# A change to a kernel

A Trainium2 kernel in raw Bass for eight cores. Each change is traced through the code before it is run; then its result is given, and at the end why.

## The inputs

From the reference program:

~~~python
D_MODEL = 2048
BATCH = 1
SEQ = 8192
DEPTH = 1
DEC_BATCH = 128
DEC_SEQ = 8
PAST_LEN = 8192
HEAD_DIM = 64
N_Q_HEADS = 16
N_KV_HEADS = 4
GROUP = N_Q_HEADS // N_KV_HEADS
ATTN_WIDTH = N_Q_HEADS * HEAD_DIM
KV_WIDTH = N_KV_HEADS * HEAD_DIM
WINDOW = 128
BLOCK = 128
CONV_CH = D_MODEL // 2
CONV_WIDTH = 31
D_FF = 256 * (-(-8 * D_MODEL // (3 * 256)))
ROPE_THETA = 10000.0
LN_EPS = 1e-5
ALPHA = (2 * DEPTH) ** 0.25
BETA = (8 * DEPTH) ** -0.25
ATTN_SCALE = HEAD_DIM ** -0.5
NEG = -1e30
N_IN = ATTN_WIDTH + 2 * KV_WIDTH + 2 * CONV_CH + 2 * D_MODEL
SPLITS = tuple(np.cumsum([ATTN_WIDTH, KV_WIDTH, KV_WIDTH, CONV_CH, CONV_CH, D_MODEL]).tolist())
def setup_inputs(seed: int = 0) -> dict:
    key = jax.random.key(seed)
    ks = jax.random.split(key, 26)
    nbuf = min(WINDOW, PAST_LEN)
    f32 = jnp.float32
    def nrm(k, shape, scale):
        return jax.random.normal(k, shape, f32) * scale
    return {
        "x_prompt": nrm(ks[0], (BATCH, SEQ, D_MODEL), 1.0),
        "x_sample": nrm(ks[1], (DEC_BATCH, DEC_SEQ, D_MODEL), 1.0),
        "c_prompt": nrm(ks[2], (BATCH, D_MODEL), 1.0),
        "c_sample": nrm(ks[3], (DEC_BATCH, D_MODEL), 1.0),
        "cache_k_win": nrm(ks[4], (DEPTH, DEC_BATCH, nbuf, N_KV_HEADS, HEAD_DIM), 1.0),
        "cache_v_win": nrm(ks[5], (DEPTH, DEC_BATCH, nbuf, N_KV_HEADS, HEAD_DIM), 1.0),
        "state_conv": nrm(ks[6], (DEPTH, DEC_BATCH, CONV_WIDTH - 1, CONV_CH), 0.5),
        "w_ada": nrm(ks[7], (DEPTH, D_MODEL, 6 * D_MODEL), 0.5 * D_MODEL ** -0.5),
        "b_ada": nrm(ks[8], (DEPTH, 6 * D_MODEL), 0.1),
        "w_in": nrm(ks[9], (DEPTH, D_MODEL, N_IN), D_MODEL ** -0.5),
        "attn_sinks": nrm(ks[10], (DEPTH, N_Q_HEADS), 0.5),
        "w_dw": nrm(ks[11], (DEPTH, CONV_WIDTH, CONV_CH), CONV_WIDTH ** -0.5),
        "b_dw": nrm(ks[12], (DEPTH, CONV_CH), 0.01),
        "cn_gain": 1.0 + nrm(ks[13], (DEPTH, CONV_CH), 0.01),
        "cn_bias": nrm(ks[14], (DEPTH, CONV_CH), 0.01),
        "w_br_attn": nrm(ks[15], (DEPTH, ATTN_WIDTH, D_MODEL), BETA * ATTN_WIDTH ** -0.5),
        "w_br_conv": nrm(ks[16], (DEPTH, CONV_CH, D_MODEL), BETA * CONV_CH ** -0.5),
        "w_out": nrm(ks[17], (DEPTH, D_MODEL, D_MODEL), BETA * D_MODEL ** -0.5),
        "ln1_gain": 1.0 + nrm(ks[18], (DEPTH, D_MODEL), 0.01),
        "ln1_bias": nrm(ks[19], (DEPTH, D_MODEL), 0.01),
        "w_ffn_gate": nrm(ks[20], (DEPTH, D_MODEL, D_FF), D_MODEL ** -0.5),
        "w_ffn_up": nrm(ks[21], (DEPTH, D_MODEL, D_FF), D_MODEL ** -0.5),
        "w_ffn_down": nrm(ks[22], (DEPTH, D_FF, D_MODEL), BETA * D_FF ** -0.5),
        "ln2_gain": 1.0 + nrm(ks[23], (DEPTH, D_MODEL), 0.01),
        "ln2_bias": nrm(ks[24], (DEPTH, D_MODEL), 0.01),
    }
~~~

## The kernel

This version passes the check below. Parts that the changes do not touch are left out, as marked.

~~~python
import numpy as np
from contextlib import ExitStack
import concourse.bass as bass
import concourse.mybir as mybir
from concourse.bass_utils import run_bass_kernel_spmd
F32 = mybir.dt.float32
BF16 = mybir.dt.bfloat16
AF = mybir.ActivationFunctionType
ALU = mybir.AluOpType
AX = mybir.AxisListType
D = 2048
NCORE = 8
ALPHA = 2.0 ** 0.25
EPS = 1e-5
# ... lines 15 to 21 stand in the diff
FT = [(0, 16), (16, 32), (32, 44)]
TILES = [8, 0, 1, 2, 3, 4, 5, 6, 7]
ALL = (0, 1, 2, 3, 4, 5, 6, 7)
ATT = [("s", n, 0) for n in range(4)] + [("p", b, i) for b in range(8) for i in range(4)]
NU = len(ATT)
def start_order():
    out, t = [], 0
    for k in range(16):
        out.append(("ada", k % 2, k // 2))
        while t < 10 and (t + 1) * 16 <= (k + 1) * 10:
# ... lines 32 to 49 stand in the diff
        out.append(("br", j))
        if j + 3 < 16:
            out.append(("gate", j + 3))
    return out
def ffn_units(th):
    lo, hi = FT[th]
    if th == 1:
        return [(j, c) for j in range(lo, hi) for c in range(3)]
    if th == 2:
        return [(j, c) for j in range(lo, hi - 2) for c in range(3)] + [(j, c) for c in range(3) for j in (hi - 2, hi - 1)]
    return [(0, 0), (0, 1), "T7", (1, 0), (1, 1), "T8", (0, 2), (1, 2)] + [(j, c) for j in range(2, hi) for c in range(3)]
# ... lines 61 to 67 stand in the diff
            out.append(("gate", j))
        elif j % 2 == 0:
# ... lines 70 to 78 left out
class Flag:
    def __init__(self, sem, at):
        self.sem, self.at, self.n = sem, at, 0
    def up(self, ins, key=None):
        ins.then_inc(self.sem, 1)
        self.n += 1
        if key is not None:
            self.at[key] = self.n
    def note(self, key):
        self.at[key] = self.n
class Landed:
    def __init__(self, sem, at):
        self.sem, self.at, self.n = sem, at, 0
    def up(self, ins, key=None):
        ins.then_inc(self.sem, 16)
        self.n += 16
        if key is not None:
            self.at[key] = self.n
    def note(self, key):
        self.at[key] = self.n
class Lane:
    def __init__(self, e, flag, final):
        self.e, self.flag, self.final, self.seen = e, flag, final, {}
    def wait_ge(self, flag, key):
        value = flag.at[key] if self.final else flag.at.get(key, 0)
        if value > self.seen.get(id(flag), 0):
            self.seen[id(flag)] = value
            self.e.wait_ge(flag.sem, value)
# ... lines 107 to 109 left out
    def go(self, ins, key=None):
        self.flag.up(ins, key)
    def step(self, ins, key=None):
        if self.flag.n > 0:
            ins._wait_ge(self.flag.sem, self.flag.n)
        self.flag.up(ins, key)
def emit(nc, at, bank, final):
    def din(name, shape):
        return nc.dram_tensor(name, list(shape), F32, kind="ExternalInput").ap()
    def dout(name, shape):
        return nc.dram_tensor(name, list(shape), F32, kind="ExternalOutput").ap()
    def dtmp(name, shape):
        return nc.dram_tensor(name, list(shape), F32, kind="Internal").ap()
# ... lines 123 to 129 stand in the diff
    stconv = din("stconv", [16, 30, 1024])
    w1 = din("w1", [14, 128, 4096])
    wgt = din("wgt", [16, 128, 4096])
    wbr = din("wbr", [8, 128, 4096])
    wo = din("wo", [8, 128, 4096])
# ... lines 135 to 142 stand in the diff
    lngb = din("lngb", [4, D])
    ropec = din("ropec", [128, 1280])
    ropes = din("ropes", [128, 1280])
    flagd = din("flagd", [128, 1])
    identd = din("identd", [128, 128])
# ... lines 148 to 157 left out
    modD = dtmp("modD", [2, 17, D])
    x1D = dtmp("x1D", [9, 128, D])
    with ExitStack() as st:
        def flag(name):
            return Flag(st.enter_context(nc.semaphore(name)), at.setdefault(name, {}))
        def landed(name):
            return Landed(st.enter_context(nc.semaphore(name)), at.setdefault(name, {}))
        def place(name, shape, dt, off):
            return nc.alloc_sbuf_tensor_at(name, list(shape), dt, offset=off)
        pe_done, act_done, dve_done = flag("pe_done"), flag("act_done"), flag("dve_done")
        ring_in = [landed(f"ring{i}_in") for i in range(NRING)]
        wo_in = {k: landed(f"wo{k}_in") for k in (0, 1, 2, 4, 5)}
        dx_in, du_in, dv_in = landed("dx_in"), landed("du_in"), landed("dv_in")
# ... lines 171 to 186 stand in the diff
        QO = UT + 40960
        GLU = QO + 18432
# ... lines 189 to 195 stand in the diff
        YO = UT + 126976
        RING = YO + 36864
        cur = [M0]
        def small(name, shape, dt=F32):
            size = int(np.prod(shape[1:])) * (4 if dt == F32 else 2)
            t = place(name, shape, dt, cur[0])
            cur[0] += -(-size // 32) * 32
            assert cur[0] <= TAB
            return t
        identb = small("identb", [128, 128], BF16)
        onesf = small("onesf", [128, 128])
        csT = small("csT", [128, 16, 17], BF16)
# ... lines 208 to 214 stand in the diff
        nsink = small("nsink", [128, 5, 4])
        flg = small("flg", [128, 1])
# ... lines 217 to 219 left out
        rstd0 = small("rstd0", [128, 2])
        nmr0 = small("nmr0", [128, 2])
# ... lines 222 to 229 stand in the diff
        uT = place("uT", [128, 16, 1280], BF16, UT)
        qT = place("qT", [128, 8, 1152], BF16, QO)
# ... lines 232 to 238 stand in the diff
        ysq = place("ysq", [128, 3, 384], F32, RO + 4608)
# ... lines 240 to 242 left out
        diag = place("diag", [128, 31, 128], BF16, DG)
# ... lines 244 to 246 left out
        P = [place(f"P{i}", [128, 4, 256], BF16, TM + 2048 * i) for i in range(2)]
        PT = place("PT", [128, 4, 2, 128], BF16, TM + 4096)
        Ob = place("Ob", [128, 256], BF16, TM + 6144)
# ... lines 250 to 252 left out
        xs = [place(f"xs{i}", [128, D], F32, YO + 8192 * i) for i in range(2)]
# ... lines 254 to 261 stand in the diff
        convT = place("convT", [128, 8, 1152], BF16, GLU)
# ... lines 263 to 286 left out
        def pool_program(e):
# ... lines 288 to 318 left out
            for key in ORDER:
# ... lines 320 to 331 left out
                if key == ("glu", 0):
                    mask_in.up(e.dma_start(out=mk[:], in_=maskd.rearrange("p (k c) -> p k c", c=256)))
# ... lines 334 to 342 stand in the diff
                    pool.wait_ge(act_done, ("convT", 2, 7))
                    for k in range(3):
                        wo_in[k].up(e.dma_start(out=woR[k][:], in_=wo[k]), "all")
                if key == ("gu", 36):
                    pool.wait_ge(pe_done, ("down", 1))
                    dx_in.up(e.dma_start(out=dxR[:], in_=w5[16]), "all")
# ... lines 349 to 355 stand in the diff
                    sp.wait_ge(xs_in[t % 2], t - 2)
                xs_in[t % 2].up(e.dma_start(out=xs[t % 2][:], in_=xin[t]), t)
                if t == 1:
                    const_in.up(e.dma_start(out=flg[:], in_=flagd))
# ... lines 360 to 372 stand in the diff
            sp.wait_ge(dve_done, "kf")
# ... lines 374 to 388 stand in the diff
            for t in range(8):
                gs_in.up(e.dma_start(out=g1s[t * 16:(t + 1) * 16, :], in_=modD[0, 1:17, :]), "all")
            sp.wait_ge(wo_in[5], "all")
            lng_in.up(e.dma_start(out=gain1[:], in_=lngb[0:1, :].broadcast_to([128, D])), "gain")
            sp.wait_ge(pe_done, ("br", 15))
            gp_in.up(e.dma_start(out=g1p[:], in_=modD[0, 0:1, :].broadcast_to([128, D])), "all")
            xres_in[1].up(e.dma_start(out=XS[1][:], in_=xin[TILES[1] + 1]), 1)
            sp.wait_ge(lng_in, "gain")
            lng_in.up(e.dma_start(out=bias1[:], in_=lngb[1:2, :].broadcast_to([128, D])), "all")
            xres_in[2].up(e.dma_start(out=XS[2][:], in_=xin[TILES[2] + 1]), 2)
            for p in range(9):
                sp.wait_ge(dve_done, ("x1", p))
                x1_out[p % 3].up(e.dma_start(out=x1D[TILES[p]], in_=XS[p % 3][:]), p)
                if p + 3 < 9:
                    sp.wait_ge(act_done, ("z1", p))
                    sp.wait_ge(x1_out[p % 3], p)
                    xres_in[p % 3].up(e.dma_start(out=XS[p % 3][:], in_=xin[TILES[p + 3] + 1]), p + 3)
            sp.wait_ge(act_done, ("z1", 8))
            sp.wait_ge(pe_done, ("T1", 8))
            for k in range(3):
                sp.wait_ge(x1_out[k], 6 + k)
            sp.wait_ge(pe_done, ("gu", 4))
# ... lines 411 to 413 left out
            for t in range(9):
                sp.wait_ge(pe_done, ("gu", 5 + t))
                xr_in[t].up(e.dma_start(out=XR[:, t, :], in_=x1D[t]), "all")
            sp.wait_ge(pe_done, ("gu", 20))
# ... lines 418 to 420 left out
            sp.wait_ge(pe_done, ("gu", 43))
            sp.wait_ge(ring_in[SLOT[("dl", 5)] % NRING], SLOT[("dl", 5)])
# ... lines 423 to 435 left out
        def pe_program(e):
            pe = Lane(e, pe_done, final)
            cursor, holder = {}, {}
            def take(u, among=ALL):
# ... lines 440 to 442 left out
                if b in holder:
                    for reader in (act_done, dve_done):
                        if ("free", holder[b]) in reader.at:
                            pe.wait_ge(reader, ("free", holder[b]))
# ... lines 447 to 455 left out
            def slot(*key):
                n = SLOT[key]
                pe.wait_ge(ring_in[n % NRING], n)
                return ring[n % NRING]
            def release(*key):
                pe_done.note(("ring", SLOT[key]))
            def group(out, pairs, u=None):
                for i, (lhsT, rhs) in enumerate(pairs):
                    ins = e.matmul(out, lhsT=lhsT, rhs=rhs, start=(i == 0), stop=(i == len(pairs) - 1))
                if u is not None:
                    pe_done.up(ins, u)
            def ada_cols(v, b, among):
                r = slot("ada", v, b)[:].rearrange("p (k c) -> p k c", c=256)
                u = ("ada", v, b)
                p = ps[take(u, among)]
                for jj in range(2):
                    for kc in range(16):
# ... lines 473 to 484 stand in the diff
                    pv = ps[b][:].bitcast(BF16).rearrange("p (k c) -> p k c", c=128)
                    for k8 in range(8):
                        kc = half * 8 + k8
                        ins = e.transpose(out=pv[:, k8, :], in_=ztile[:, kc * 128:(kc + 1) * 128], identity=identb[:])
                    pe_done.up(ins, (*u, half))
                pe_done.note(u)
            pe.wait_ge(ident_in, "ident")
            pe.wait_ge(act_done, "silu")
            for item in start_order():
                if item[0] == "ada":
                    ada_cols(item[1], item[2], ALL)
                else:
                    pe.wait_ge(act_done, ("z", item[1]))
                    turn(("T0", item[1]), zt0[item[1] % 2])
            def proj(name, i, chunks, ws):
                r = slot(name, i) if i is not None else slot(name)
                rv = r[:].rearrange("p (k c) -> p k c", c=256)
                for c, (lo, hi) in enumerate(chunks):
                    for w in ws:
                        u = (name, i, c, w)
                        p = ps[take(u)]
                        for kc in range(16):
                            pe.wait_ge(dve_done, ("u", kc))
# ... lines 508 to 548 left out
            def turn_p(n):
                u = ("PT", n)
                pv = ps[take(u, (4,))][:].bitcast(BF16).rearrange("p (h k q) -> p h k q", h=4, k=2)
                pe.wait_ge(act_done, ("exp", n))
                for h in range(4):
                    for kt in range(2):
                        ins = e.transpose(out=pv[:, h, kt, :], in_=P[n % 2][:, h, kt * 128:(kt + 1) * 128], identity=identb[:])
                pe_done.up(ins, u)
            def values(n):
                kind, b, i = ATT[n]
                u = ("O", n)
                p = ps[take(u, (5,))]
                pe.wait_ge(act_done, ("free", ("PT", n)))
# ... lines 562 to 575 stand in the diff
                u = ("OT", n)
                pv = ps[take(u, (5,))][:].bitcast(BF16)
                if kind == "p":
                    for gp in range(2):
                        ins = e.transpose(out=pv[:, gp * 128:(gp + 1) * 128], in_=Ob[:, gp * 128:(gp + 1) * 128], identity=identb[:])
# ... lines 581 to 585 left out
            def conv(i8, c, h):
                u = ("conv", i8, c)
                if h == 0:
                    p = ps[take(u, (6, 7))]
                else:
                    p = ps[bank[u]]
                pe.wait_ge(dve_done, ("diag", i8, h))
                npc = 384 if c < 2 else 256
                c0 = CH[c][0] - 126
                for w in range(16 * h, 31 if h else 16):
                    ins = e.matmul(p[:, 0:npc], lhsT=diag[:, w, :], rhs=gluT[:, i8, c0 + w:c0 + w + npc], start=(w == 0), stop=(w == 30),
                                   skip_group_check=True)
                    if c == 2:
# ... lines 599 to 622 stand in the diff
            pe.wait_ge(dve_done, ("free", ("O", NU - 1)))
            turn_o(NU - 1)
            for kind, j in gate_order():
# ... lines 626 to 640 left out
                else:
                    r = slot("brw", j // 2)[:].rearrange("p (j k c) -> p j k c", j=2, c=128)
                    pe.wait_ge(dve_done, ("free", ("OT", NU - 1)))
                    for c in range(3):
                        for w, src in ((0, qT), (1, convT)):
                            if w == 1:
                                pe.wait_ge(act_done, ("convT", c, 7))
# ... lines 648 to 651 left out
            def turn_x1(p):
                pe.wait_ge(act_done, ("z1", p))
# ... lines 654 to 732 left out
        def act_program(e):
            act = Lane(e, act_done, final)
            def psum(u):
                act.wait_ge(pe_done, u)
                return ps[bank.get(u, 0)]
            act.wait_ge(const_in, "all")
# ... lines 739 to 765 left out
            for t in range(10):
                u = ("v", t)
# ... lines 768 to 786 stand in the diff
                    act.wait_ge(gf_out[1], 7)
                p = ps[bank.get(("conv", i8, c), 0)]
                act.go(e.activation(out=Y[:, i8, c, :], in_=p[:, 0:384], func=AF.Identity, bias=cvT[:, i8, 0:1], scale=1.0), ("free", ("conv", i8, c)))
                if k >= 2:
# ... lines 791 to 806 stand in the diff
                for w in range(2):
# ... lines 808 to 877 left out
        def dve_program(e):
            dve = Lane(e, dve_done, final)
            def psum(u):
                dve.wait_ge(pe_done, u)
# ... lines 882 to 897 stand in the diff
                dve.go(e.tensor_copy(out=uT[:, 8:16, t * 128:(t + 1) * 128], in_=p[:].bitcast(BF16).rearrange("p (k c) -> p k c", c=128)), ("free", u))
            def stat(t):
# ... lines 900 to 904 left out
                dve.wait_ge(act_done, ("root", t))
# ... lines 906 to 917 left out
            dve.wait_ge(act_done, ("free", ("T0", 9, 0)))
# ... lines 919 to 924 left out
            for i8 in range(8):
                for c, (lo, hi) in enumerate(GCH):
# ... lines 927 to 929 left out
                    dve.wait_ge(act_done, ("sgt", k))
                    if c < 2:
                        dve.go(e.tensor_tensor(out=gluT[:, i8, lo - 96:hi - 96], in0=p[:, 0:hi - lo], in1=sgt[k % 2][:, 0:hi - lo], op=ALU.mult), ("free", u))
# ... lines 933 to 938 left out
                        dve.step(e.tensor_tensor(out=gf[i8 % 2][:], in0=p[:, 0:384], in1=sgt[k % 2][:, 0:384], op=ALU.mult), ("free", u))
# ... lines 940 to 942 left out
            dve.wait_ge(rope_in, "all")
            def rope(name, i, c, lo, hi, dst_a, dst_b, fp):
# ... lines 945 to 948 left out
                dve.go(e.tensor_tensor(out=rt[1][:, 0:n], in0=pa[:, 0:n], in1=rsin[:, lo:hi], op=ALU.mult), ("free", ua))
                pb = psum(ub)
                dve.go(e.tensor_tensor(out=rt[2][:, 0:n], in0=pb[:, 0:n], in1=rsin[:, lo:hi], op=ALU.mult))
                dve.go(e.tensor_tensor(out=rt[3][:, 0:n], in0=pb[:, 0:n], in1=rcos[:, lo:hi], op=ALU.mult), ("free", ub))
                dve.step(e.tensor_tensor(out=dst_a, in0=rt[0][:, 0:n], in1=rt[2][:, 0:n], op=ALU.subtract))
                dve.go(e.tensor_tensor(out=dst_b, in0=rt[3][:, 0:n], in1=rt[1][:, 0:n], op=ALU.add), ("rope", name, i, c))
                if fp:
                    dve.go(e.tensor_tensor(out=kf[:, 0, :], in0=rt[0][:, n - 256:n], in1=rt[2][:, n - 256:n], op=ALU.subtract))
# ... lines 957 to 965 stand in the diff
                                     in_=qT[:, :, 1024:1152].rearrange("p (i a) (t s) -> p a i t s", a=2, s=16)[:, ab, :, :, :]), "qs")
# ... lines 967 to 990 stand in the diff
                pv = psum(u)[:].bitcast(BF16)
                if kind == "p":
                    dve.go(e.tensor_copy(out=qT[:, 2 * i:2 * i + 2, b * 128:(b + 1) * 128], in_=pv[:, 0:256].rearrange("p (g q) -> p g q", g=2)), ("free", u))
# ... lines 994 to 1028 stand in the diff
                if n + 1 < NU:
                    biggest(n + 1)
                if n > 0:
                    turned_o(n - 1)
                for i8, c in older:
# ... lines 1034 to 1058 stand in the diff
            dve_done.note("sums")
            turned_o(NU - 1)
            for c in range(3):
                pm = psum(("stat", c, 0))
                dve.step(e.tensor_copy(out=cm[:, c, :], in_=pm[:, 0:384]), ("free", ("stat", c, 0)))
                dve.step(e.tensor_tensor(out=cr[:, c, :], in0=cm[:, c, :], in1=cm[:, c, :], op=ALU.mult))
                pq = psum(("stat", c, 1))
                dve.step(e.tensor_tensor(out=cr[:, c, :], in0=pq[:, 0:384], in1=cr[:, c, :], op=ALU.subtract), ("free", ("stat", c, 1)))
                dve_done.note(("cvar", c))
            for c in range(3):
                dve.wait_ge(act_done, ("croot", c))
                dve.go(e.reciprocal(out=cr[:, c, :], in_=cr[:, c, :]))
                for i8 in range(8):
# ... lines 1072 to 1077 stand in the diff
                    pa = psum(ua)
                    dve.wait_ge(act_done, ("free", ("gate", j, 1, c)))
                    dve.step(e.tensor_tensor(out=tA[:], in0=pa[:, 0:384], in1=sg[j % 3][:, 0, c * 384:(c + 1) * 384], op=ALU.mult), ("free", ua))
                    pc = psum(uc)
                    dve.go(e.tensor_tensor(out=tB[:], in0=pc[:, 0:384], in1=sg[j % 3][:, 1, c * 384:(c + 1) * 384], op=ALU.mult), ("free", uc))
# ... lines 1083 to 1088 left out
                dve.step(e.tensor_tensor(out=tw[:], in0=p[:], in1=G[:, cs], op=ALU.mult), ("free", u))
# ... lines 1090 to 1100 left out
            def before1(p):
                pp = p % 2
                dve.wait_ge(act_done, ("var1", p))
                dve.wait_ge(lng_in, "all")
# ... lines 1105 to 1156 left out
                dve.go(e.tensor_tensor(out=hT[:, jj, c * 384:(c + 1) * 384], in0=p[:, 0:384], in1=(tA if k % 2 == 0 else tB)[:], op=ALU.mult), ("free", u))
# ... lines 1158 to 1176 left out
                            dve.step(e.tensor_tensor(out=tW[:], in0=p[:], in1=(g2s if t == 8 else g2p)[:, cs], op=ALU.mult), ("free", u))
# ... lines 1178 to 1208 left out
    at, bank = {}, {}
# ... lines 1210 to 1221 left out
    return np.concatenate(parts, axis=1)
# ... lines 1223 to 1227 left out
def kernel(x_prompt, x_sample, c_prompt, c_sample, cache_k_win, cache_v_win, state_conv,
# ... lines 1229 to 1240 left out
    w1 = np.stack([_tile_w(w_in0[:, cols], 256)[0] for cols in glu + [ks, np.arange(1280, 1536)] + qs])
    wgt = np.stack([_tile_w(w_in0[:, np.concatenate([3584 + np.arange(j * 128, (j + 1) * 128), 5632 + np.arange(j * 128, (j + 1) * 128)])], 256)[0]
                    for j in range(16)])
    rows = np.concatenate([((2 * gp + x) * 4 + i) * 64 + head for i in range(4) for gp in range(2) for x in range(2)])
    wba, wbc = f(w_br_attn)[0][rows], f(w_br_conv)[0]
    wbr = np.stack([_tile_units([m[:, j * 128:(j + 1) * 128] for j in (2 * p, 2 * p + 1) for m in (wba, wbc)]) for p in range(8)])
    wo = f(w_out)[0].reshape(2, 8, 128, 4, 512).transpose(3, 0, 2, 1, 4).reshape(8, 128, 4096)
    wg, wu = f(w_ffn_gate)[0], f(w_ffn_up)[0]
    w4 = np.stack([_tile_units([wg[:, j * 128:(j + 1) * 128], wu[:, j * 128:(j + 1) * 128]]) for j in range(44)])
    wd = f(w_ffn_down)[0].reshape(44, 128, D)
    w5 = np.concatenate([wd[0:32].reshape(2, 2, 8, 128, 4, 512).transpose(0, 4, 1, 3, 2, 5).reshape(16, 128, 4096),
# ... lines 1252 to 1259 stand in the diff
    sinkd = np.concatenate([sinkp, sinks], axis=1).reshape(128, 20)
    wdwd = f(w_dw)[0].reshape(31, 8, 128).transpose(2, 1, 0).reshape(128, 248)
    cvd = np.stack([f(b_dw)[0], f(cn_gain)[0], f(cn_bias)[0]]).reshape(3, 8, 128).transpose(2, 1, 0).reshape(128, 24)
    lngb = np.stack([f(ln1_gain)[0], f(ln1_bias)[0], f(ln2_gain)[0], f(ln2_bias)[0]])
    identd = np.eye(128, dtype=np.float32)
# ... lines 1265 to 1276 left out
    for c in range(NCORE):
# ... lines 1278 to 1280 left out
        ck, cv, stc = cache_k_win[0, c * 16:(c + 1) * 16], cache_v_win[0, c * 16:(c + 1) * 16], state_conv[0, c * 16:(c + 1) * 16]
        pos = np.concatenate([c * 1024 - 128 + np.arange(1152), 8192 + np.arange(128) // 16])
# ... lines 1283 to 1292 stand in the diff
    if "nc" not in _CACHE:
# ... lines 1294 to 1310 left out
    return tuple(np.ascontiguousarray(a).astype(np.float32) for a in out)
~~~

## The check

Each version is built for the chip and then run in the instruction-level simulator with its race detector on. The run must end, and the outputs must be finite and agree with the reference within bounds. A version can fail by a data race, a semaphore race, a deadlock, NaN or inf, wrong values, a read of memory that it has not written, or a refusal by the build. The simulator fills memory that was never written with NaN and refuses most reads of bytes that still belong to an earlier tile.

## Change 1, to the kernel above

~~~diff
--- before.py
+++ after.py
@@ -15,7 +15,6 @@
 NEG = -1e30
 RT2048 = 2048.0 ** 0.5
 NRING = 4
-NBSL = 5
 CH = [(128, 512), (512, 896), (896, 1280)]
 GCH = [(96, 512), (512, 896), (896, 1280)]
 KCH = [(0, 512), (512, 896), (896, 1280)]
@@ -32,18 +31,27 @@
             out.append(("T", t))
             t += 1
     return out
+CORD = (1, 2, 0, 3, 4, 5, 6, 7)
 def pieces():
-    late = [("ada", 2, b) for b in range(8)] + [("ada", v, b) for b in range(8) for v in (3, 4)] + [("ada", 5, b) for b in range(8)]
-    conv = [("conv", i8, c, h) for i8 in range(8) for c in range(3) for h in range(2)]
-    steps = [late[2 * n:2 * n + 2] for n in range(4)]
-    late = late[8:]
-    mixed = []
-    for k in range(24):
-        mixed += [conv[2 * k], conv[2 * k + 1], late[k]]
+    def rows(v):
+        out = []
+        for b in range(8):
+            out.append(("ada", v, b))
+            if b > 1 and b % 2 == 0:
+                out.append(("row", v, b // 2 - 1))
+        return out + [("row", v, 3)]
+    late = rows(2) + [("ada", v, b) for b in range(8) for v in (3, 4)] + rows(5)
+    conv = [("conv", i8, c, h) for i8 in CORD for c in range(3) for h in range(2)]
+    steps = [late[0:2], conv[0:2]]
+    late, conv = late[2:], conv[2:]
+    for n in (3, 3, 2, 2):
+        steps.append(conv[:n] + late[:2])
+        late, conv = late[2:], conv[n:]
+    nl, nc = len(late), len(conv)
     for n in range(32):
-        steps.append(mixed[72 * n // 32:72 * (n + 1) // 32])
+        steps.append(conv[nc * n // 32:nc * (n + 1) // 32] + late[nl * n // 32:nl * (n + 1) // 32])
     return steps
-PIECES = pieces()
+PRE_A, PRE_B, *PIECES = pieces()
 def gate_order():
     out = [("gate", 0), ("gate", 1), ("gate", 2)]
     for j in range(16):
@@ -61,7 +69,7 @@
 def ring_order():
     out = [("ada", v, b) for kind, v, b in [x for x in start_order() if x[0] == "ada"]]
     out += [("glu", i) for i in range(8)] + [("k",), ("v",)] + [("q", i) for i in range(4)]
-    for step in PIECES:
+    for step in [PRE_A, PRE_B] + PIECES:
         out += [p for p in step if p[0] == "ada"]
     for kind, j in gate_order():
         if kind == "gate":
@@ -123,7 +131,7 @@
     xin = din("xin", [10, 128, D])
     cT = din("cT", [128, 16 * 17])
     kcTd = din("kcTd", [128, 2 * 16 * 128])
-    vcd = din("vcd", [128, 16 * 256])
+    vcd = din("vcd", [128, 16 * 260])
     stTd = din("stTd", [128, 8, 480])
     cachek = din("cachek", [16, 128, 256])
     cachev = din("cachev", [16, 128, 256])
@@ -135,8 +143,7 @@
     w4 = din("w4", [44, 128, 4096])
     w5 = din("w5", [22, 128, 4096])
     wa = din("wa", [48, 128, 4096])
-    badaT = din("badaT", [128, 64])
-    badar = din("badar", [2, D])
+    badaT = din("badaT", [128, 96])
     sinkd = din("sinkd", [128, 20])
     wdwd = din("wdwd", [128, 8 * 31])
     cvd = din("cvd", [128, 24])
@@ -171,16 +178,16 @@
         const_in, ident_in, mask_in, rope_in = landed("const_in"), landed("ident_in"), landed("mask_in"), landed("rope_in")
         state_in, cache_in = landed("state_in"), landed("cache_in")
         xs_in = [landed(f"xs{i}_in") for i in range(2)]
-        bsl_in = [landed(f"bsl{i}_in") for i in range(NBSL)]
-        row_out = [landed(f"row{i}_out") for i in range(2)]
+        row_out = landed("row_out")
         gf_out = [landed(f"gf{i}_out") for i in range(2)]
         kv_out, copy_out, y_out = landed("kv_out"), landed("copy_out"), landed("y_out")
         xres_in = [landed(f"xres{i}_in") for i in range(3)]
         x1_out = [landed(f"x1_{i}_out") for i in range(3)]
         gs_in, gp_in, lng_in, g2_in, lng2_in = landed("gs_in"), landed("gp_in"), landed("lng_in"), landed("g2_in"), landed("lng2_in")
         xr_in = [landed(f"xr{t}_in") for t in range(9)]
-        pair = [st.enter_context(nc.psum_tensor(f"pair{i}", [128, 1024], F32)) for i in range(4)]
-        ps = [pair[i // 2][:, (i % 2) * 512:(i % 2 + 1) * 512] for i in range(8)]
+        quad = [st.enter_context(nc.psum_tensor(f"quad{i}", [128, 2048], F32)) for i in range(2)]
+        pair = [quad[i // 2][:, (i % 2) * 1024:(i % 2 + 1) * 1024] for i in range(4)]
+        ps = [quad[i // 4][:, (i % 4) * 512:(i % 4 + 1) * 512] for i in range(8)]
         M0 = 16512
         TAB = M0 + 12800
         UT = TAB + 3072
@@ -189,7 +196,7 @@
         GS = GLU + 16896
         KO = GS + 9728
         VO = KO + 5120
-        RO = VO + 5120
+        RO = VO + 5248
         DG = RO + 10240
         MO = DG + 7936
         TM = MO + 1280
@@ -208,7 +215,9 @@
         tW2 = place("tW2", [128, 1024], F32, cur[0])
         mod1 = small("mod1", [128, 2, 16, 17])
         mod2 = small("mod2", [128, 2, 16, 17])
-        bT = small("bT", [128, 4, 16])
+        mod3 = small("mod3", [128, 2, 16, 17])
+        bT = small("bT", [128, 6, 16])
+        identf = small("identf", [128, 128])
         wdwT = small("wdwT", [128, 8, 31])
         cvT = small("cvT", [128, 8, 3])
         sink = small("sink", [128, 5, 4])
@@ -222,8 +231,7 @@
         sx = small("sx", [128, 2, 6, 4])
         rs = small("rs", [128, 2, 4])
         ln = small("ln", [128, 2, 12])
-        rowsb = [small(f"rowsb{i}", [17, 256]) for i in range(2)]
-        bsl = [small(f"bsl{i}", [17, 256]) for i in range(2)] + [place(f"bsl{i}", [17, 256], F32, TAB + 1024 * (i - 2)) for i in range(2, NBSL)]
+        rowq = place("rowq", [17, 512], F32, TAB)
         tA = place("tA", [128, 384], F32, TAB)
         tB = place("tB", [128, 384], F32, TAB + 1536)
         tW = place("tW", [128, 512], F32, TAB)
@@ -232,7 +240,7 @@
         gluT = place("gluT", [128, 8, 1056], BF16, GLU)
         gs = place("gs", [128, 8, 608], BF16, GS)
         kT = place("kT", [128, 2, 1280], BF16, KO)
-        vb = place("vb", [128, 10, 256], BF16, VO)
+        vb = place("vb", [128, 10, 4, 65], BF16, VO)
         rcos = place("rcos", [128, 1280], F32, RO)
         rsin = place("rsin", [128, 1280], F32, RO + 5120)
         ysum = place("ysum", [128, 3, 384], F32, RO)
@@ -254,8 +262,8 @@
         sgt = [place(f"sgt{i}", [128, 416], F32, YO + 1664 * i) for i in range(2)]
         gf = [place(f"gf{i}", [128, 384], F32, YO + 3328 + 1536 * i) for i in range(2)]
         rt = [place(f"rt{i}", [128, 512], F32, YO + 6400 + 2048 * i) for i in range(4)]
-        kcT = place("kcT", [128, 2, 16, 128], BF16, YO + 16384)
-        vcb = place("vcb", [128, 16, 256], BF16, YO + 24576)
+        kcT = place("kcT", [128, 2, 16, 128], BF16, YO + 16256)
+        vcb = place("vcb", [128, 16, 4, 65], BF16, YO + 24448)
         msn = place("msn", [128, 16, 128], BF16, YO + 32768)
         qs = place("qs", [128, 2, 16, 32], BF16, YO)
         Y = place("Y", [128, 8, 3, 384], F32, YO)
@@ -334,9 +342,10 @@
                     mask_in.up(e.dma_start(out=msc[:], in_=mscd))
                     mask_in.up(e.dma_start(out=msn[:], in_=msnd.rearrange("p (k c) -> p k c", c=128)), "all")
                 if key == ("glu", 2):
+                    pool.wait_ge(act_done, ("z", 9))
                     cache_in.up(e.dma_start(out=kcT[:], in_=kcTd.rearrange("p (a s c) -> p a s c", a=2, s=16)))
                 if key == ("glu", 4):
-                    cache_in.up(e.dma_start(out=vcb[:], in_=vcd.rearrange("p (s c) -> p s c", c=256)), "all")
+                    cache_in.up(e.dma_start(out=vcb[:], in_=vcd.rearrange("p (s g c) -> p s g c", g=4, c=65)), "all")
                 if key == ("glu", 6):
                     state_in.up(e.dma_start(out=gs[:, :, 0:480], in_=stTd), "all")
                 if key == ("gate", 9):
@@ -349,7 +358,7 @@
         def sp_program(e):
             sp = Lane(e, None, final)
             const_in.up(e.dma_start(out=craw[:], in_=cT))
-            const_in.up(e.dma_start(out=bT[:], in_=badaT.rearrange("p (v c) -> p v c", v=4)))
+            const_in.up(e.dma_start(out=bT[:], in_=badaT.rearrange("p (v c) -> p v c", v=6)))
             for t in range(10):
                 if t >= 2:
                     sp.wait_ge(act_done, ("z", t - 2))
@@ -360,13 +369,9 @@
                     const_in.up(e.dma_start(out=wdwT[:], in_=wdwd.rearrange("p (i w) -> p i w", w=31)))
                     const_in.up(e.dma_start(out=cvT[:], in_=cvd.rearrange("p (i w) -> p i w", w=3)))
                     const_in.up(e.dma_start(out=sink[:], in_=sinkd.rearrange("p (i w) -> p i w", w=4)), "all")
+            rope_in.up(e.dma_start(out=identf[:], in_=identd))
             rope_in.up(e.dma_start(out=rcos[:], in_=ropec))
             rope_in.up(e.dma_start(out=rsin[:], in_=ropes), "all")
-            def bias_slice(k):
-                c0 = (k % 8) * 256
-                bsl_in[k % NBSL].up(e.dma_start(out=bsl[k % NBSL][:], in_=badar[k // 8:k // 8 + 1, c0:c0 + 256].broadcast_to([17, 256])), k)
-            for k in range(NBSL):
-                bias_slice(k)
             for i8 in range(8):
                 sp.wait_ge(dve_done, ("gf", i8))
                 gf_out[i8 % 2].up(e.dma_start(out=cnew[i8], in_=gf[i8 % 2][:, 226:384]), i8)
@@ -374,15 +379,11 @@
             kv_out.up(e.dma_start(out=knew, in_=kf[:]))
             sp.wait_ge(act_done, "vf")
             kv_out.up(e.dma_start(out=vnew, in_=vf[:]), "all")
-            for k in range(NBSL, 16 + NBSL):
-                sp.wait_ge(dve_done, ("row", k - NBSL))
-                c0 = ((k - NBSL) % 8) * 256
-                row_out[(k - NBSL) % 2].up(e.dma_start(out=modD[(k - NBSL) // 8, :, c0:c0 + 256], in_=rowsb[(k - NBSL) % 2][:]), k - NBSL)
-                if k < 16:
-                    sp.wait_ge(bsl_in[k % NBSL], k - NBSL)
-                    bias_slice(k)
-            for k in range(2):
-                sp.wait_ge(row_out[k], 14 + k)
+            for g in range(2):
+                for q in range(4):
+                    sp.wait_ge(dve_done, ("row", g, q))
+                    row_out.up(e.dma_start(out=modD[g, :, q * 512:(q + 1) * 512], in_=rowq[:]), (g, q))
+            sp.wait_ge(row_out, (1, 3))
             sp.wait_ge(act_done, ("convT", 2, 7))
             xres_in[0].up(e.dma_start(out=XS[0][:], in_=xin[9]), 0)
             sp.wait_ge(pe_done, ("gate", 15))
@@ -473,12 +474,14 @@
                         ins = e.matmul(p[:, jj * 32:jj * 32 + 17], lhsT=r[:, kc, jj * 128:(jj + 1) * 128], rhs=csT[:, kc, :], start=(kc == 0), stop=(kc == 15))
                 pe_done.up(ins, u)
                 release("ada", v, b)
-            def ada_rows(v, b, among):
-                r = slot("ada", v, b)[:].rearrange("p (k c) -> p k c", c=256)
-                u = ("ada", v, b)
+            def gate_row(v, q, among):
+                u = ("row", v, q)
                 p = ps[take(u, among)]
-                group(p[0:17, 0:256], [(csT[:, kc, :], r[:, kc, :]) for kc in range(16)], u)
-                release("ada", v, b)
+                for b in (2 * q, 2 * q + 1):
+                    pe.wait_ge(dve_done, ("free", ("ada", v, b)))
+                for k in range(4):
+                    ins = e.matmul(p[0:17, k * 128:(k + 1) * 128], lhsT=mod3[:, v // 4, 4 * q + k, :], rhs=identf[:], start=True, stop=True)
+                pe_done.up(ins, u)
             def turn(u, ztile):
                 for half in range(2):
                     b = take((*u, half))
@@ -562,14 +565,14 @@
                 for h in range(4):
                     if kind == "p":
                         for kt in range(2):
-                            ins = e.matmul(p[:, h * 64:(h + 1) * 64], lhsT=PT[:, h, kt, :], rhs=vb[:, b + kt, h * 64:(h + 1) * 64],
+                            ins = e.matmul(p[:, h * 65:(h + 1) * 65], lhsT=PT[:, h, kt, :], rhs=vb[:, b + kt, h, :],
                                            start=(kt == 0), stop=(kt == 1))
                     else:
                         s = 4 * b + h
                         for g in range(4):
                             row = slice(32 * g, 32 * g + 32)
-                            e.matmul(p[row, h * 64:(h + 1) * 64], lhsT=PT[:, h, 0, row], rhs=vcb[:, s, g * 64:(g + 1) * 64], start=True, stop=False)
-                            ins = e.matmul(p[row, h * 64:(h + 1) * 64], lhsT=PT[:, h, 1, row], rhs=vb[:, 9, g * 64:(g + 1) * 64], start=False, stop=True)
+                            e.matmul(p[row, h * 65:(h + 1) * 65], lhsT=PT[:, h, 0, row], rhs=vcb[:, s, g, :], start=True, stop=False)
+                            ins = e.matmul(p[row, h * 65:(h + 1) * 65], lhsT=PT[:, h, 1, row], rhs=vb[:, 9, g, :], start=False, stop=True)
                 pe_done.up(ins, u)
             def turn_o(n):
                 kind, b, i = ATT[n]
@@ -599,24 +602,29 @@
                         ins = e.matmul(p[:, 256:384], lhsT=diag[:, w, :], rhs=gs[:, i8, w * 16:w * 16 + 128], start=False, stop=(w == 30),
                                        skip_group_check=True)
                 pe_done.up(ins, (*u, h))
+            for v, b in [a[1:] for a in PRE_A]:
+                ada_cols(v, b, (4,))
+            pe.wait_ge(rope_in, "all")
             pe.wait_ge(mask_in, "all")
             pe.wait_ge(cache_in, "all")
             pe.wait_ge(state_in, "all")
             pe.wait_ge(act_done, ("v", 9))
             pe.wait_ge(dve_done, "qs")
             scores(0)
+            for i8, c, h in [a[1:] for a in PRE_B]:
+                conv(i8, c, h)
             for n in range(NU):
-                turn_p(n)
                 if n + 1 < NU:
                     scores(n + 1)
+                turn_p(n)
                 if n > 0:
                     pe.wait_ge(dve_done, ("free", ("O", n - 1)))
                     turn_o(n - 1)
                 for kind, *a in PIECES[n]:
                     if kind == "conv":
                         conv(*a)
-                    elif a[0] in (2, 5):
-                        ada_rows(*a, (4,))
+                    elif kind == "row":
+                        gate_row(*a, (4,))
                     else:
                         ada_cols(*a, (4,))
                 values(n)
@@ -768,19 +776,18 @@
                 p = psum(u)
                 if t >= 8:
                     act.go(e.activation(out=vf[:, t - 8, :], in_=p[:, 0:256], func=AF.Copy), "vf")
-                act.go(e.activation(out=vb[:, t, :], in_=p[:, 0:256], func=AF.Copy), ("free", u))
+                act.go(e.activation(out=vb[:, t, :, 0:64], in_=p[:, 0:256].rearrange("p (h d) -> p h d", h=4), func=AF.Copy), ("free", u))
                 act_done.note(("v", t))
             def exps(n):
                 m = n % 2
                 act.wait_ge(dve_done, ("negm", n))
                 for h in range(4):
                     p = ps[bank.get(("S", n, h), 0)]
-                    act.go(e.activation(out=P[m][:, h, :], in_=p[:, 0:256], func=AF.Exp, bias=sx[:, m, 1, h:h + 1], scale=0.125,
-                                        accum_out=sx[:, m, 3, h:h + 1]), ("free", ("S", n, h)))
+                    act.go(e.activation(out=P[m][:, h, :], in_=p[:, 0:256], func=AF.Exp, bias=sx[:, m, 1, h:h + 1], scale=0.125), ("free", ("S", n, h)))
                 act_done.note(("exp", n))
                 act.go(e.activation(out=sx[:, m, 4, :], in_=sx[:, m, 2, :], func=AF.Exp), ("esk", n))
             def conv(i8, c):
-                k = 3 * i8 + c
+                k = 3 * CORD.index(i8) + c
                 act.wait_ge(pe_done, ("conv", i8, c, 1))
                 if k == 0:
                     act.wait_ge(gf_out[0], 6)
@@ -791,16 +798,16 @@
                     act.wait_ge(dve_done, ("sum", k - 2))
                 act.step(e.activation(out=sq[k % 2][:], in_=Y[:, i8, c, :], func=AF.Square), ("sq", k))
             exps(0)
-            later = []
+            later = [(a[0], a[1]) for kind, *a in PRE_B if a[2] == 1]
             for n in range(NU):
                 u = ("PT", n)
                 p = psum(u)
                 act.go(e.activation(out=PT[:].rearrange("p h k q -> p (h k q)"), in_=p[:].bitcast(BF16), func=AF.Copy), ("free", u))
+                if n + 1 < NU:
+                    exps(n + 1)
                 for i8, c in later:
                     conv(i8, c)
                 later = [(a[0], a[1]) for kind, *a in PIECES[n] if kind == "conv" and a[2] == 1]
-                if n + 1 < NU:
-                    exps(n + 1)
             for i8, c in later:
                 conv(i8, c)
             def gate(j):
@@ -882,16 +889,17 @@
                 return ps[bank.get(u, 0)]
             dve.go(e.memset(onesf[:], 1.0 / 1024))
             dve.go(e.memset(eps_t[:], EPS))
+            dve.go(e.memset(vb[:, :, :, 64:65], 1.0))
             dve.wait_ge(const_in, "all")
             dve.go(e.tensor_scalar(out=bT[:, 1, :], in0=bT[:, 1, :], scalar1=1.0, scalar2=None, op0=ALU.add))
             dve.go(e.tensor_scalar(out=bT[:, 3, :], in0=bT[:, 3, :], scalar1=1.0, scalar2=None, op0=ALU.add), "bT")
             dve.go(e.tensor_scalar(out=nsink[:], in0=sink[:], scalar1=-1.0, scalar2=None, op0=ALU.mult))
             def ada_cols(v, b):
                 u = ("ada", v, b)
-                dst, src = (mod1, v) if v < 2 else (mod2, v - 3)
+                dst, src, row = {0: (mod1, 0, 0), 1: (mod1, 1, 1), 2: (mod3, 0, 4), 3: (mod2, 0, 2), 4: (mod2, 1, 3), 5: (mod3, 1, 5)}[v]
                 p = psum(u)
                 dve.go(e.tensor_tensor(out=dst[:, src, 2 * b:2 * b + 2, :], in0=p[:, 0:64].rearrange("p (j c) -> p j c", j=2)[:, :, 0:17],
-                                       in1=bT[:, 2 * (v > 1) + src, 2 * b:2 * b + 2].unsqueeze(2).to_broadcast([128, 2, 17]), op=ALU.add), ("free", u))
+                                       in1=bT[:, row, 2 * b:2 * b + 2].unsqueeze(2).to_broadcast([128, 2, 17]), op=ALU.add), ("free", u))
             def turned0(t):
                 u = ("T0", t, 1)
                 p = psum(u)
@@ -957,9 +965,21 @@
                     dve.go(e.tensor_tensor(out=kf[:, 1, :], in0=rt[3][:, n - 256:n], in1=rt[1][:, n - 256:n], op=ALU.add), "kf")
             for c, (lo, hi) in enumerate(KCH):
                 rope("k", None, c, lo, hi, kT[:, 0, lo:hi], kT[:, 1, lo:hi], c == 2)
+            def diagonal(i8, h):
+                lo, hi = (0, 16) if h == 0 else (16, 31)
+                at = CORD.index(i8)
+                if at > 0:
+                    dve.wait_ge(pe_done, ("conv", CORD[at - 1], 2, h))
+                dve.go(e.tensor_tensor(out=diag[:, lo:hi, :], in0=identb[:].unsqueeze(1).to_broadcast([128, hi - lo, 128]),
+                                       in1=wdwT[:, i8, lo:hi].unsqueeze(2).to_broadcast([128, hi - lo, 128]), op=ALU.mult), ("diag", i8, h))
             for i in range(4):
                 for c, (lo, hi) in enumerate(CH):
                     rope("q", i, c, lo, hi, qT[:, 2 * i, lo - 128:hi - 128], qT[:, 2 * i + 1, lo - 128:hi - 128], False)
+                if i == 1:
+                    dve.wait_ge(ident_in, "ident")
+                    dve.wait_ge(kv_out, "all")
+                if 1 <= i < 3:
+                    diagonal(CORD[0], i - 1)
             dve.fence()
             for ab in range(2):
                 dve.go(e.tensor_copy(out=qs[:, ab, :, :].rearrange("p s (i t) -> p i t s", i=4),
@@ -967,24 +987,21 @@
             def biggest(n):
                 m = n % 2
                 dve.wait_ge(pe_done, ("S", n))
-                for h in range(4):
-                    p = ps[bank.get(("S", n, h), 0)]
-                    dve.go(e.tensor_reduce(out=sx[:, m, 0, h:h + 1], in_=p[:, 0:256], axis=AX.X, op=ALU.max))
+                dve.go(e.tensor_reduce(out=sx[:, m, 0, :], in_=quad[0][:].rearrange("p (h c) -> p h c", h=4)[:, :, 0:256], axis=AX.X, op=ALU.max))
                 i = 4 if ATT[n][0] == "s" else ATT[n][2]
                 if n >= 2:
                     dve.wait_ge(act_done, ("esk", n - 2))
                 dve.step(e.scalar_tensor_tensor(out=sx[:, m, 1, :], in0=sx[:, m, 0, :], scalar=-0.125, in1=nsink[:, i, :], op0=ALU.mult, op1=ALU.min))
                 dve.step(e.tensor_tensor(out=sx[:, m, 2, :], in0=sx[:, m, 1, :], in1=sink[:, i, :], op=ALU.add), ("negm", n))
-            def recip(n):
+            def norm(n):
                 m = n % 2
+                u = ("O", n)
+                p = psum(u)[:, 0:260].rearrange("p (h d) -> p h d", h=4)
                 dve.wait_ge(act_done, ("esk", n))
-                dve.step(e.tensor_tensor(out=sx[:, m, 3, :], in0=sx[:, m, 3, :], in1=sx[:, m, 4, :], op=ALU.add))
+                dve.step(e.tensor_tensor(out=sx[:, m, 3, :], in0=p[:, :, 64], in1=sx[:, m, 4, :], op=ALU.add))
                 dve.step(e.reciprocal(out=sx[:, m, 5, :], in_=sx[:, m, 3, :]))
-            def norm(n):
-                u = ("O", n)
-                p = psum(u)
-                dve.step(e.tensor_tensor(out=Ob[:].rearrange("p (h d) -> p h d", h=4), in0=p[:, 0:256].rearrange("p (h d) -> p h d", h=4),
-                                         in1=sx[:, n % 2, 5, :].unsqueeze(2).to_broadcast([128, 4, 64]), op=ALU.mult), ("free", u))
+                dve.step(e.tensor_tensor(out=Ob[:].rearrange("p (h d) -> p h d", h=4), in0=p[:, :, 0:64],
+                                         in1=sx[:, m, 5, :].unsqueeze(2).to_broadcast([128, 4, 64]), op=ALU.mult), ("free", u))
             def turned_o(n):
                 kind, b, i = ATT[n]
                 u = ("OT", n)
@@ -994,35 +1011,24 @@
                 else:
                     dst = qT[:, :, 1024:1152].rearrange("p (i g) (t s) -> p g i t s", g=2, s=16)
                     src = pv[:, 0:512].rearrange("p (h g x i t) -> p h g x i t", h=4, g=2, x=2, i=4)
-                    for h in range(4):
-                        for x in range(2):
-                            half = slice(64 * x, 64 * x + 64)
-                            for g in range(2):
-                                dve.go(e.tensor_copy(out=dst[half, g, :, :, 4 * b + h], in_=src[half, h, g, x, :, :]), ("free", u))
+                    for x in range(2):
+                        half = slice(64 * x, 64 * x + 64)
+                        for g in range(2):
+                            dve.go(e.tensor_copy(out=dst[half, g, :, :, 4 * b:4 * b + 4].rearrange("p i t h -> p h i t"), in_=src[half, :, g, x, :, :]), ("free", u))
             def sums(i8, c):
-                k = 3 * i8 + c
+                k = 3 * CORD.index(i8) + c
                 dve.wait_ge(act_done, ("sq", k))
-                if i8 == 0:
+                if k < 3:
                     dve.step(e.tensor_copy(out=ysum[:, c, :], in_=Y[:, i8, c, :]))
                     dve.go(e.tensor_copy(out=ysq[:, c, :], in_=sq[k % 2][:]), ("sum", k))
                 else:
                     dve.step(e.tensor_tensor(out=ysum[:, c, :], in0=ysum[:, c, :], in1=Y[:, i8, c, :], op=ALU.add))
                     dve.go(e.tensor_tensor(out=ysq[:, c, :], in0=ysq[:, c, :], in1=sq[k % 2][:], op=ALU.add), ("sum", k))
-            def diagonal(i8, h):
-                lo, hi = (0, 16) if h == 0 else (16, 31)
-                if i8 > 0:
-                    dve.wait_ge(pe_done, ("conv", i8 - 1, 2, h))
-                dve.go(e.tensor_tensor(out=diag[:, lo:hi, :], in0=identb[:].unsqueeze(1).to_broadcast([128, hi - lo, 128]),
-                                       in1=wdwT[:, i8, lo:hi].unsqueeze(2).to_broadcast([128, hi - lo, 128]), op=ALU.mult), ("diag", i8, h))
             dve.wait_ge(mask_in, "all")
-            dve.wait_ge(ident_in, "ident")
+            for v, b in [a[1:] for a in PRE_A]:
+                ada_cols(v, b)
             biggest(0)
-            recip(0)
-            dve.wait_ge(kv_out, "all")
-            diagonal(0, 0)
-            diagonal(0, 1)
-            older, later = [], []
-            rows = 0
+            older, later = [], [(a[0], a[1]) for kind, *a in PRE_B if a[2] == 1]
             for n in range(NU):
                 if n > 0:
                     norm(n - 1)
@@ -1034,25 +1040,22 @@
                     sums(i8, c)
                 older, later = later, []
                 for kind, *a in PIECES[n]:
-                    if kind == "ada" and a[0] in (2, 5):
-                        u = ("ada", *a)
-                        dve.wait_ge(bsl_in[rows % NBSL], rows)
-                        if rows >= 2:
-                            dve.wait_ge(row_out[rows % 2], rows - 2)
+                    if kind == "row":
+                        u = ("row", *a)
+                        g, q = a[0] // 4, a[1]
+                        if g + q > 0:
+                            dve.wait_ge(row_out, (g, q - 1) if q > 0 else (0, 3))
                         p = psum(u)
-                        dve.go(e.tensor_tensor(out=rowsb[rows % 2][:], in0=p[0:17, 0:256], in1=bsl[rows % NBSL][:], op=ALU.add), ("free", u))
-                        dve_done.note(("row", rows))
-                        rows += 1
+                        dve.go(e.tensor_copy(out=rowq[:], in_=p[0:17, :]), ("free", u))
+                        dve_done.note(("row", g, q))
                     elif kind == "ada":
                         ada_cols(*a)
                     elif kind == "conv":
                         i8, c, h = a
-                        if c == 2 and i8 < 7:
-                            diagonal(i8 + 1, h)
+                        if c == 2 and i8 != CORD[-1]:
+                            diagonal(CORD[CORD.index(i8) + 1], h)
                         if h == 1:
                             later.append((i8, c))
-                if n + 1 < NU:
-                    recip(n + 1)
             norm(NU - 1)
             for i8, c in older + later:
                 sums(i8, c)
@@ -1072,6 +1075,7 @@
                     dve.step(e.tensor_tensor(out=Y[:, i8, c, :], in0=Y[:, i8, c, :], in1=cm[:, c, :], op=ALU.subtract))
                     dve.step(e.tensor_tensor(out=Y[:, i8, c, :], in0=Y[:, i8, c, :], in1=cr[:, c, :], op=ALU.mult), ("cnorm", c, i8))
             dve.wait_ge(act_done, ("convT", 2, 7))
+            dve.wait_ge(row_out, (1, 3))
             for j in range(16):
                 for c in range(3):
                     ua, uc = ("br", j, c, 0), ("br", j, c, 1)
@@ -1252,8 +1256,7 @@
                          wd[32:44].reshape(6, 2, 128, D).transpose(0, 2, 1, 3).reshape(6, 128, 4096)])
     wa = _tile_w(f(w_ada)[0], 256)
     ba = f(b_ada)[0].reshape(6, D)
-    badaT = ba[[0, 1, 3, 4]].reshape(4, 16, 128).transpose(2, 0, 1).reshape(128, 64)
-    badar = ba[[2, 5]]
+    badaT = ba[[0, 1, 3, 4, 2, 5]].reshape(6, 16, 128).transpose(2, 0, 1).reshape(128, 96)
     sk = f(attn_sinks)[0].reshape(4, 4)
     sinkp = np.broadcast_to(sk.T[None], (128, 4, 4))
     sinks = np.broadcast_to(np.repeat(sk.reshape(16), 8)[:, None, None], (128, 1, 4))
@@ -1283,10 +1286,10 @@
         ang = pos.astype(np.float32)[None, :] * inv[np.arange(128) % 32][:, None]
         maskd = np.concatenate([m_prev, m_own, m_none if c == 0 else m_prev, m_own], axis=1)
         m = dict(xin=xin, cT=cvec.reshape(17, 16, 128).transpose(2, 1, 0).reshape(128, 272), kcTd=halves(ck),
-                 vcd=cv.reshape(16, 128, 256).transpose(1, 0, 2).reshape(128, -1),
+                 vcd=np.concatenate([cv.reshape(16, 128, 4, 64), np.ones((16, 128, 4, 1), np.float32)], axis=3).transpose(1, 0, 2, 3).reshape(128, -1),
                  stTd=stc.reshape(16, 30, 8, 128).transpose(3, 2, 1, 0).reshape(128, 8, 480),
                  cachek=ck.reshape(16, 128, 256), cachev=cv.reshape(16, 128, 256), stconv=stc,
-                 w1=w1, wgt=wgt, wbr=wbr, wo=wo, w4=w4, w5=w5, wa=wa, badaT=badaT, badar=badar, sinkd=sinkd, wdwd=wdwd, cvd=cvd, lngb=lngb,
+                 w1=w1, wgt=wgt, wbr=wbr, wo=wo, w4=w4, w5=w5, wa=wa, badaT=badaT, sinkd=sinkd, wdwd=wdwd, cvd=cvd, lngb=lngb,
                  ropec=np.cos(ang), ropes=np.sin(ang), flagd=np.full((128, 1), 0.0 if c == 0 else 1.0), identd=identd,
                  maskd=maskd, mscd=mscd, msnd=msnd)
         in_maps.append({k: np.ascontiguousarray(v, dtype=np.float32) for k, v in m.items()})
~~~

### Trace

1. Hunks in diff order.
 - Schedule: `CORD` order, `pieces()` gains `row` items, `PRE_A`, `PRE_B` and 36 steps; `ring_order` follows.
 - Inputs: `vcd` has 260 columns per sequence; `badaT` has six rows; `badar` is gone.
 - Semaphores and PSUM: one `row_out` replaces two plus the `bsl_in` set; two four-bank `quad` tensors.
 - SBUF: `RO` moves by 128; `mod3`, `identf`, `rowq` are new; `vb` and `vcb` get 65 columns per head; `kcT` and `vcb` move.
 - Pool and SP: a wait on `("z", 9)`; `identf` load; row stores from `rowq`.
 - PE: `gate_row`, 65-wide values, `PRE_A`/`PRE_B`, `scores(n+1)` before `turn_p(n)`.
 - ACT: strided `vb` write, no `accum_out`, `exps` before `conv`, `k` by `CORD`.
 - DVE: ones memset, early `diagonal`, one-instruction `tensor_reduce` in `biggest`, `norm` with denominator, wider `turned_o`, row copies, a wait before `br`.

2. Step lists. `rows(v)` gives b0, b1, b2, row0, b3, b4, row1, b5, b6, row2, b7, row3: 12 items, so `late` has 40. `PRE_A` takes 2, four steps take 8, 32 steps share 30. Conv halves: 48 − 2 − 10 = 36 over 32 steps. `PIECES` has 4 + 32 = 36 = `NU`. PE, DVE and the ring consume the same order.

3. Space. `vb` needs 10·260·2 = 5200 of 5248 bytes. `kcT` spans YO+16256 to 24448; `vcb` needs 16·520 = 8320 and ends at 32768, where `msn` starts. Small tiles lose 4096 (two `rowsb`, two `bsl`) and gain 2176 + 128 + 512, so they shrink. From `TM` to `YO` there were 11264 bytes, now 11136; `Ob` ends at TM+6656. The tiles of lines 250 to 252 are left out, so that end is not decidable here.

4. Does `kcT` hit `xs[1]`? `xs[1]` ends at YO+16384, 128 bytes into `kcT`. Its last tile is t = 9, consumed by ACT's z. `pool.wait_ge(act_done, ("z", 9))` orders the load. Can that wait stall what z 9 needs? The 16 ada loads stand ahead of glu 2 in the ring, and z 9 needs no glu weight. No cycle.

5. Early conv against the old contents of `Y`. `Y[1]` is YO+4608 to 9216, over `gf` and `rt[0..1]`; `Y[2]` runs to 13824. ACT at k = 0 waits `gf_out[0], 6` and `gf_out[1], 7`. The PE issues `PRE_B` after waiting for `"qs"`, which follows every rope, so `rt` is dead. `qs` lies in YO to 2048, under `Y[0]`: the first 12 halves are i8 = 1 and 2, so i8 = 0 starts in step 4, after `scores(3)` in trip 2. `Y[3]`, over `kcT`, and `Y[5]`, over `vcb`, come later. This is what `CORD` buys.

6. First diagonals now sit between ropes. `dve.wait_ge(kv_out, "all")` at i = 1 needs SP to store kf and vf; vf needs the `v` projection, which the PE issues before q. SP needs nothing from later DVE code, so the wait is met.

7. Conv handshake by hand. k = 0 is in `PRE_B`; step 0 finishes k = 1 and opens k = 2; step 1 finishes k = 2 and k = 3. ACT runs k = 0 in trip 0, k = 1 in trip 1, k = 2 and 3 in trip 2. DVE sums k = 0 in trip 1, k = 1 in trip 2. ACT's k = 3 wants sum 1, which in DVE trip 2 follows `biggest(3)` and needs only sq 1 from ACT trip 1. PE's take for k = 3 wants k = 1 freed in ACT trip 1, which needs negm 2, and that needs S(2), issued at the head of PE trip 1. The later steps hold at most two halves, a looser case. At the end DVE runs `older + later` and ACT its remaining `later`.

8. Diagonal reuse: h = 0 for i8 = 2 waits for `("conv", 1, 2, 0)` of step 0; h = 1 waits for `("conv", 1, 2, 1)`, the first item of step 1, ahead of k = 3's second half. The last channel is skipped by `i8 != CORD[-1]`. `k < 3` initialises the sums for i8 = 1, the first channel.

9. Attention pipeline. `scores(n+1)` takes the banks freed by `exps(n)` of ACT trip n−1. `exps(n+1)` overwrites P[(n+1)%2] after ACT has waited for PT(n), which the PE issued after PT(n−1). Can `esk` n+1 overwrite sx[m,4] before `norm(n-1)` reads it? DVE runs `norm(n-1)` before `biggest(n+1)`, and ACT waits for negm n+1; the steps order it.

10. `biggest` reads quad[0], banks 0 to 3, after S(n) completes; the PE refills only after `exps`. Is bank h always head h? The take in `scores` is left out. Even permuted, sx[m,1,h] is the one shift in both the P exponent and the sink exponent, so the ratio survives barring overflow.

11. Denominator column. In values, column 64 of each head is the sum of bf16 P. Its ones come from `vcd` and from `e.memset(vb[:, :, :, 64:65], 1.0)`; ACT writes only 0:64. The PE's `"qs"` wait covers the memset and `("v", 9)` the rest. Four heads use 260 fp32 columns, inside one bank. Each start/stop pair closes before the next in its quadrant; per the Trainium skill's PSUM page a start clears the bits of the bank × quadrant, not the data, so finished heads stand. `norm` has one PSUM input per instruction. Could an early tile share `VO`'s bytes and wipe the ones? The placements of `zt0` and `craw` are left out.

12. Gate rows. `gate_row` waits for ada b = 2q and 2q+1, which fill chunks 4q to 4q+3; four matmuls against fp32 `identf` fill 512 columns of 17 rows. `rope_in` covers `identf`. Biases: v = 2 uses row 4, v = 5 row 5, matching [0, 1, 3, 4, 2, 5]; the +1 rows 1 and 3 still serve v = 1 and 4. PE blocks on DVE within a trip, but DVE's work ahead of it needs only items already issued.

13. `rowq`: each copy waits for the preceding store, so one store is in flight. The Trainium skill's DMA page says only the full 16 means that all data landed; serial stores make each count exact. `tA` shares these bytes, and `dve.wait_ge(row_out, (1, 3))` stands before the first `br` product. SP waits for the same count before reading `modD`.

14. `turned_o` for decode: destination and source both become p h i t, three free dimensions of 4, 4, 8; partitions match. Bank 5 is reused only after `("free", ("OT", n-1))`.

15. Weighing: no printed line yields a fault. The riskiest new access is ACT's early write of `Y[1]`, closed by the two `gf_out` waits and by `"qs"` ahead of `PRE_B`. What remains are unseen placements near `TM` and under `vb`. The forecast is that it passes.

Verdict before the run: it passes the check (chance of passing: 77 in 100).

### Result

The version passed the check. It also gave the right result on a Trainium2 chip.

## Why change 1 passed

A near version failed with a data race:

~~~text
PsumBankConflict: PSUM bank conflict (core 0): DVE READ(quad1) and the earlier PE WRITE(quad1) both use PSUM bank 5, partitions 0-31, and nothing orders them: the earlier instruction is PE instruction #2452 and engine DVE is only synchronized with PE instructions through #2422.
Prior Instruction I-3427 :  PE Matmult out=[dt.float32@quad1_set+707:[[2048, 32], [1, 65]]] in=[dt.bfloat16@vb_74_set+2340:[[2600, 128], [1, 65]], dt.bfloat16@PT_89_set+896:[[1024, 128], [1, 32]]] start_tensor_calc=False stop_tensor_calc=True tile_size=(128, 32) tile_position=(0, 0) 
[cut]
~~~

From that version to this one:

~~~diff
--- before.py
+++ after.py
@@ -189,5 +189,4 @@
         pair = [quad[i // 2][:, (i % 2) * 1024:(i % 2 + 1) * 1024] for i in range(4)]
         ps = [quad[i // 4][:, (i % 4) * 512:(i % 4 + 1) * 512] for i in range(8)]
-        ps += [ps[5][:, 384:448], ps[5][:, 448:512]]
         M0 = 16512
         TAB = M0 + 12800
@@ -628,5 +627,5 @@
                         gate_row(*a, (4,))
                     else:
-                        ada_cols(*a, (8, 9))
+                        ada_cols(*a, (4,))
                 values(n)
             pe.wait_ge(dve_done, ("free", ("O", NU - 1)))
~~~

The place most easily broken is PSUM bank sharing among the pieces interleaved with attention. The rule comes from the message and the Trainium skill's PSUM page: engines are kept apart by bank and quadrant, and disjoint columns still collide.

The near version added `ps += [ps[5][:, 384:448], ps[5][:, 448:512]]` and let the interleaved `ada_cols` take `(8, 9)`. `take` tracks holders per index, so neither side knew of the other: indices 8 and 9 did not know that bank 5 was held by O or OT, and the `take(u, (5,))` ahead of the next values did not wait for the reader of index 8 or 9. The reported write starts at quad1 element 707 = 512 + 195, and 195 = 3·65: the fourth sequence (`h` = 3) of a decode unit's values, partitions 0-31, with `vb` as moving operand. The DVE read is likely the bias add in `ada_cols`; the message gives only `DVE READ(quad1)`. DVE was synchronized through PE instruction #2422, while the write was #2452.

Here `ada_cols(*a, (4,))` puts those columns in bank 4. There PT, row and ada units share one holder, and `pe.wait_ge(reader, ("free", holder[b]))` makes the next PE write wait for the previous reader. Bank 5 keeps O and OT alone, through `take(u, (5,))` and `pe.wait_ge(dve_done, ("free", ("O", n - 1)))`.

The trace in hindsight. Step 14 came nearest to the deciding risk, closing bank 5 for O and OT. Bank 4, shared by `turn_p`, `ada_cols` and `gate_row`, was never traced: steps 12 and 13 follow the rows through data and stores, not the bank, and step 15 ranks `Y[1]` riskiest instead. Steps 3 and 11 left placements open near `TM` and under `vb`, and step 10 the bank-to-head order, all resting on left-out lines; the passing run met no fault there in simulation, and the chip result was right.

To carry over. When PSUM work is interleaved or a bank is cut into sub-slices, check that one holder record covers each whole bank, so that a PE write waits for any other engine's read there, even at disjoint columns.
